# A change to a kernel

A Trainium2 kernel in raw Bass. Each change is traced through the code before it is run; then its result is given, and at the end why.

## The inputs

From the reference program:

~~~python
D_MODEL = 1024
BATCH = 1
SEQ = 1024
DEPTH = 1
DEC_BATCH = 8
DEC_SEQ = 1
PAST_LEN = 256
PAGE_SIZE = 128
N_HEADS = 8
HEAD_DIM = 64
ATT_WIDTH = N_HEADS * HEAD_DIM
IDX_HEADS = 4
IDX_DIM = 64
TOPK_MAX = 256
Q_BLOCK = 128
N_BUCKETS = 32
MAX_DISTANCE = 128
SSM_WIDTH = 512
GROUP = 16
N_GROUPS = SSM_WIDTH // GROUP
STATE_DIM = 64
DT_MIN = 0.001
DT_MAX = 0.1
D_FF = 4 * D_MODEL
CONV_W = 3
EPS = 1e-6
SPLITS = (ATT_WIDTH, ATT_WIDTH, ATT_WIDTH, IDX_HEADS * IDX_DIM, IDX_DIM, IDX_HEADS, SSM_WIDTH, D_MODEL, D_MODEL)
IN_WIDTH = sum(SPLITS)
kernel_name = "dsa_s5_gated_hybrid_step"
~~~

The reference program's inputs, by name, type and shape:

~~~text
x_prompt: float32 [1, 1024, 1024]
x_sample: float32 [8, 1, 1024]
cache_k: float32 [1, 20, 128, 8, 64]
cache_v: float32 [1, 20, 128, 8, 64]
cache_kidx: float32 [1, 20, 128, 64]
state_ssm_re: float32 [1, 8, 32, 64]
state_ssm_im: float32 [1, 8, 32, 64]
state_conv: float32 [1, 8, 2, 8192]
page_table: int32 [8, 2]
rel_bias: float32 [32, 8]
w_in: float32 [1, 1024, 4420]
g_pre_mix: float32 [1, 1024]
g_post_mix: float32 [1, 1024]
lam_re: float32 [1, 32, 64]
lam_im: float32 [1, 32, 64]
log_dt: float32 [1, 32]
b_re: float32 [1, 32, 64, 16]
b_im: float32 [1, 32, 64, 16]
c_re: float32 [1, 32, 16, 64]
c_im: float32 [1, 32, 16, 64]
d_skip: float32 [1, 512]
w_glu: float32 [1, 512, 512]
b_glu: float32 [1, 512]
w_att_out: float32 [1, 512, 1024]
w_ssm_out: float32 [1, 512, 1024]
w_o: float32 [1, 1024, 1024]
g_pre_ffn: float32 [1, 1024]
g_post_ffn: float32 [1, 1024]
w_up: float32 [1, 1024, 8192]
conv_w: float32 [1, 3, 8192]
conv_b: float32 [1, 8192]
w_down: float32 [1, 4096, 1024]
~~~

## The kernel

This version passes the check below. Parts that the changes do not touch are left out, as marked.

~~~python
from collections import namedtuple
from contextlib import ExitStack
import itertools
import math
import numpy as np
import concourse.bass as bass
from concourse import mybir
ALU = mybir.AluOpType
ACT = mybir.ActivationFunctionType
AX = mybir.AxisListType
F32 = mybir.dt.float32
F32R = mybir.dt.float32r
I32 = mybir.dt.int32
P = 128
D = 1024
KD = D // P
NP = 1024
NS = 8
T = NP + NS
NT = NP // P
# ... lines 21 to 23 left out
H, HD = 8, 64
AW = H * HD
# ... lines 26 to 31 left out
SW, GC, NG, ST = 512, 16, 32, 64
L = 8
NC = NP // L
FF = 4096
# ... lines 36 to 42 left out
    pe.matmul(out, wh, xh, start=first, stop=False)
    pe.matmul(out, wh, xl, start=False, stop=False)
    return pe.matmul(out, wl, xh, start=False, stop=last)
def project(pe, ps, slot, wh, wl, xh, xl, kt, m=P, first=True, last=True, cs=range(3)):
# ... lines 47 to 52 left out
def thirds(ps, slot, m=P):
# ... lines 54 to 72 left out
class SsmParameters:
# ... lines 74 to 99 left out
    def load_small(self, sp, g):
        for q, src in enumerate((g.lam_re, g.lam_im)):
            for half in range(2):
                sp.dma_start(self.lam_st[:, q, half, :], src).then_inc(self.par_in, 16)
# ... lines 104 to 121 left out
        ps = g.ps
# ... lines 123 to 128 left out
        ps = g.ps
# ... lines 130 to 136 left out
        ps, steps = g.ps, [0]
# ... lines 138 to 242 left out
def phase_mix(nc, g):
    GB, NBATCH = 4, NG // 4
    US0 = 32
    with ExitStack() as ctx:
        sb = lambda n, s, d=F32: ctx.enter_context(nc.sbuf_tensor("j_" + n, s, d))
        ps, par = g.ps, g.par
# ... lines 249 to 253 left out
        wh = sb("wh", [P, 2, KD, P], F32R)
        wl = sb("wl", [P, 2, KD, P], F32R)
# ... lines 256 to 329 left out
        w_hi, w_lo, third_done, evac = (sem(s) for s in ("w_hi", "w_lo", "third_done", "evac"))
# ... lines 331 to 353 left out
        def pair(s):
            n = scores[s][2]
            return rel[:, s % 2, 0:2 * n].rearrange("p (h c) -> p h c", h=2)
# ... lines 357 to 368 left out
        def _(sp):
            def load_w(v):
                col, n, _ = units[v]
                if v >= 2:
                    sp.wait_ge(w_lo, v - 1)
# ... lines 374 to 427 left out
            for v in range(NU):
# ... lines 429 to 449 left out
                if v == 1:
                    par.load_large(sp, g)
                    for q, parts in enumerate(((g.state_re, g.state_im), (g.state_im, g.state_re))):
                        for half, src in enumerate(parts):
                            rows = src.rearrange("s g p -> (s g) p").rearrange("(t r) p -> r t p", r=P)
                            sp.dma_start(st[:, :, q, half * ST:(half + 1) * ST], rows).then_inc(st_in, 16)
# ... lines 456 to 491 left out
        def _(pool):
# ... lines 493 to 497 left out
            def low(v):
                s, n = v % 2, units[v][1]
                pool.wait_ge(w_hi, v + 1)
                pool.tensor_tensor(wl[:, s, :, 0:n], wst[:, s, :, 0:n], wh[:, s, :, 0:n].bitcast(F32),
                                   ALU.subtract).then_inc(w_lo, 1)
                pool.wait_ge(w_lo, v + 1)
# ... lines 504 to 568 left out
        def _(act):
            def high(v):
                s, n = v % 2, units[v][1]
                act.wait_ge(w_in[s], 16 * (v // 2 + 1))
                if v >= 2:
                    act.wait_ge(third_done, place_of[v - 2, 2] + 1)
                act.activation(wh[:, s, :, 0:n], wst[:, s, :, 0:n], ACT.Copy).then_inc(w_hi, 1)
            def relu(s):
# ... lines 577 to 580 left out
                act.activation(pair(s), ps[:, 6:8, 0:n], ACT.Relu).then_inc(rel_done, 1)
# ... lines 582 to 659 left out
            def gelu(b):
# ... lines 661 to 665 left out
                act.activation(ys, ps[0:NS, 5, 0:GB * GC], ACT.Gelu_apprx_tanh).then_inc(y_gelu, 1)
# ... lines 667 to 932 left out
        def _(pe):
            def third(v, c):
                s, n, t = v % 2, units[v][1], place_of[v, c]
                if c == 0:
                    pe.wait_ge(w_lo, v + 1)
# ... lines 938 to 1144 left out
def phase_attention(nc, g, mix_sems):
    with ExitStack() as ctx:
        sb = lambda n, s, d=F32: ctx.enter_context(nc.sbuf_tensor("t_" + n, s, d))
        ps, sem = g.ps, lambda n: g.sem("t_" + n)
        psf = ps[:, :, :].rearrange("p b c -> p (b c)")
        NLG = 4
        NPAIR = NT * H // 2
# ... lines 1152 to 1171 left out
        qm_ready, ix_turned, ix_copied, ix_w, ix_read, ix_done, ix_ready, ix_summed, ix_taken, ix_step = (
            sem("ix_" + n) for n in ("qm_ready", "turned", "copied", "w", "read", "done", "ready", "summed",
# ... lines 1174 to 1192 left out
        def half(n, e, f):
            js = blocks(n, f)
            return pt[:, n % 2, e, js[0] * P:(js[-1] + 1) * P], ps[:, bank(turn_no[n, e, f]), 0:len(js) * P]
# ... lines 1196 to 1386 left out
        def _(pe):
# ... lines 1388 to 1420 left out
            def weigh(n):
# ... lines 1422 to 1431 left out
                for j in range(i + 1):
                    for e in range(2):
                        r, h = e * HD, 2 * m + e
                        mm = pe.matmul(y_cols(n)[r:r + HD, :], vv[:, j, h * HD:(h + 1) * HD],
                                       pt[:, n % 2, e, j * P:(j + 1) * P], start=(j == 0), stop=(j == i),
                                       skip_group_check=True)
                mm.then_inc(y_done, 1)
            def index_turn(half):
                if half == 0:
                    pe.wait_ge(kx_in, 16 * 2 * NS)
                for m in range(2):
                    for q in range(2):
                        b = 4 * half + 2 * m
                        mm = pe.transpose(ps[:, 1 + 2 * half, (2 * m + q) * P:(2 * m + q + 1) * P],
# ... lines 1446 to 1458 left out
            for n in range(NPAIR + 2):
                if n == 4 * NT // 2:
                    pe.wait_ge(ix_taken, 1)
                if n < NPAIR:
# ... lines 1463 to 1465 left out
                if 1 <= n < NPAIR + 1:
# ... lines 1467 to 1471 left out
                elif n == IX + 2:
                    index_scores()
                elif n == IX + 4:
                    index_sum()
def phase_late(nc, g):
    BH = NS * H
    NTH = 3 * 4
    with ExitStack() as ctx:
        sb = lambda n, s, d=F32: ctx.enter_context(nc.sbuf_tensor("a_" + n, s, d))
        ps, sem = g.ps, lambda n: g.sem("a_" + n)
        gT, wst = g.gT, g.w_glu_st
        wh, wl = sb("wh", [P, 4, SW], F32R), sb("wl", [P, 4, SW], F32R)
        with ExitStack() as after_gate:
            late_v = after_gate.enter_context(nc.sbuf_tensor("a_late_v", [P, 4, 2, AW], F32))
        xh, xl = sb("xh", [P, 4, T], F32R), sb("xl", [P, 4, T], F32R)
# ... lines 1487 to 1489 left out
        qs, ks, vs = (sb(n, [NS, AW]) for n in ("qs", "ks", "vs"))
# ... lines 1491 to 1507 left out
        w_hi, w_lo, x_hi, x_lo, third, sig, gated, y_hi, y_lo = (
            sem(n) for n in ("w_hi", "w_lo", "x_hi", "x_lo", "third", "sig", "gated", "y_hi", "y_lo"))
        zero, picked, setup, one_set, q_hi, q_lo = (sem(n) for n in ("zero", "picked", "setup", "one_set", "q_hi", "q_lo"))
# ... lines 1511 to 1521 left out
        def _(sp):
            for dst, src in ((qs, g.d_qs), (ks, g.k_sample), (vs, g.v_sample)):
# ... lines 1524 to 1545 left out
        def _(pool):
# ... lines 1547 to 1555 left out
            def w_low(m):
                cs = slice(m * P, (m + 1) * P)
                pool.wait_ge(w_hi, m + 1)
                pool.tensor_tensor(wl[:, :, cs], wst[:, :, cs], wh[:, :, cs].bitcast(F32), ALU.subtract).then_inc(w_lo, 1)
# ... lines 1560 to 1566 left out
            pool.memset(pT[:, :], 0.0).then_inc(zero, 1)
            pool.wait_ge(w_lo, 4)
            pool.wait_ge(msk_done, 1)
            y_low(0)
            g.mw.low(pool, 0)
            y_low(1)
            g.mw.low(pool, 1)
# ... lines 1574 to 1576 left out
        def _(act):
            def w_high(m):
                cs = slice(m * P, (m + 1) * P)
                act.activation(wh[:, :, cs], wst[:, :, cs], ACT.Copy).then_inc(w_hi, 1)
            def x_high(c):
                cs = slice(c * CH, (c + 1) * CH)
                act.activation(xh[:, :, cs], gT[:, :, cs], ACT.Copy).then_inc(x_hi, 1)
# ... lines 1584 to 1601 left out
            for t in range(NTH):
# ... lines 1603 to 1605 left out
                if t in (5, 8):
                    g.mw.high(act, (t - 5) // 3)
# ... lines 1608 to 1613 left out
            act.wait_ge(zero, 1)
# ... lines 1615 to 1619 left out
        def _(dve):
# ... lines 1621 to 1625 left out
            def x_low(c):
                cs = slice(c * CH, (c + 1) * CH)
                dve.wait_ge(x_hi, c + 1)
                dve.tensor_tensor(xl[:, :, cs], gT[:, :, cs], xh[:, :, cs].bitcast(F32), ALU.subtract).then_inc(x_lo, 1)
# ... lines 1630 to 1639 left out
            def gate(m):
                dve.wait_ge(sig, 3 * m + 3)
                dve.tensor_tensor(sg[:, m % 2, :], sg[:, m % 2, :], gT[:, m, :], ALU.mult).then_inc(gated, 1)
# ... lines 1643 to 1652 left out
            gate(0)
            key_dots(2)
            key_dots(3)
            gate(1)
            step(dve.tensor_tensor(ks[:, :], ks[:, :], qs[:, :], ALU.mult))
            dve.tensor_reduce(self8[:, :], ks[:, :].rearrange("p (h c) -> p h c", h=H), AX.X, ALU.add).then_inc(self_ready, 1)
            key_dots(4)
            key_dots(5)
            gate(2)
# ... lines 1662 to 1665 left out
            gate(3)
# ... lines 1667 to 1692 left out
        def _(pe):
# ... lines 1694 to 1701 left out
            def glu(t):
# ... lines 1703 to 1705 left out
                pe.wait_ge(w_lo, m + 1)
                pe.wait_ge(x_lo, c + 1)
                for k in range(4):
                    for n, (w, x) in enumerate(((wh, xh), (wh, xl), (wl, xh))):
# ... lines 1710 to 1725 left out
            for k in range(3):
                pe.wait_ge(y_lo, k + 1)
                if k == 0:
                    pe.wait_ge(g.mw.w_lo, 1)
# ... lines 1730 to 1734 left out
            pe.wait_ge(g.mw.w_lo, 2)
# ... lines 1736 to 1748 left out
            pe.matmul(ps[0:BH, 7, :], psT[:, :], vs[:, :], start=True, stop=False, skip_group_check=True)
            for b in range(NS):
                pe.wait_ge(v_in[b], 32)
                for q in range(2):
                    o = q * NS * BH + b * BH
                    mm = pe.matmul(ps[q * BH:(q + 1) * BH, 7, :], pT[:, o:o + BH], v_page(b, q),
                                   start=(b == 0 and q == 1), stop=(b == NS - 1), skip_group_check=True)
# ... lines 1756 to 1762 left out
FT = 2 * FF // P
NPAIR = FF // P
NDOWN = NPAIR // 2
HB = T // 4
class MergeWeights:
    def __init__(self, nc, stack, sem):
        sb = lambda n, d=F32: stack.enter_context(nc.sbuf_tensor("m_" + n, [P, 2, 8, P], d, side="right"))
        self.wst, self.wh, self.wl = sb("wst"), sb("wh", F32R), sb("wl", F32R)
        self.part = stack.enter_context(nc.sbuf_tensor("m_part", [P, T], F32, side="right"))
        self.w_in = [sem(f"m_w_in{i}") for i in range(2)]
        self.w_hi, self.w_lo = sem("m_w_hi"), sem("m_w_lo")
    def load(self, sp, g, m):
        wa = g.w_att_out.rearrange("(k p) n -> p k n", p=P)
        wb = g.w_ssm_out.rearrange("(k p) n -> p k n", p=P)
        s, cs = m % 2, slice(m * P, (m + 1) * P)
        sp.dma_start(self.wst[:, s, 0:4, :], wa[:, :, cs]).then_inc(self.w_in[s], 16)
        sp.dma_start(self.wst[:, s, 4:8, :], wb[:, :, cs]).then_inc(self.w_in[s], 16)
    def high(self, act, m):
        act.wait_ge(self.w_in[m % 2], 32 * (m // 2 + 1))
        act.activation(self.wh[:, m % 2, :, :], self.wst[:, m % 2, :, :], ACT.Copy).then_inc(self.w_hi, 1)
    def low(self, pool, m):
        s = m % 2
        pool.wait_ge(self.w_hi, m + 1)
        pool.tensor_tensor(self.wl[:, s, :, :], self.wst[:, s, :, :], self.wh[:, s, :, :].bitcast(F32),
                           ALU.subtract).then_inc(self.w_lo, 1)
    def ssm_part(self, pe, g, m, k):
        wh, wl = self.wh[:, m, 4 + k, :], self.wl[:, m, 4 + k, :]
        for c in range(3):
            cs = slice(c * CH, (c + 1) * CH)
            for n, (w, x) in enumerate(((wh, g.ys_h), (wh, g.ys_l), (wl, g.ys_h))):
                mm = pe.matmul(g.ps[:, 3 * m + c, 0:CH], w, x[:, k, cs], start=(k == 0 and n == 0), stop=(k == 3 and n == 2))
        return mm
class OutWeights:
    def __init__(self, nc, g, sem):
        first = g.base + 92160
        self.wh = [nc.alloc_sbuf_tensor_at(f"o_wh{k}", [P, D], F32R, offset=first + k * 8 * D) for k in range(KD)]
        self.wl = [nc.alloc_sbuf_tensor_at(f"o_wl{k}", [P, D], F32R, offset=first + k * 8 * D + 4 * D) for k in range(KD)]
# ... lines 1800 to 1806 left out
    def high(self, act, k):
        n, count = self.landed(k)
        act.wait_ge(self.loaded[n], count)
        act.activation(self.wh[k][:, :], self.raw[k][:, :], ACT.Copy).then_inc(self.hi, 1)
    def low(self, pool, k):
        pool.wait_ge(self.hi, k + 1)
        pool.tensor_tensor(self.wl[k][:, :], self.raw[k][:, :], self.wh[k][:, :].bitcast(F32), ALU.subtract).then_inc(self.lo, 1)
Stage = namedtuple("Stage", "sync gpsimd scalar vector tensor")
def merge_stage(nc, g, ctx):
    sb = lambda n, s, d=F32: ctx.enter_context(nc.sbuf_tensor("m_" + n, s, d))
    ps, sem = g.ps, lambda n: g.sem("m_" + n)
    wst, wh, wl = g.mw.wst, g.mw.wh, g.mw.wl
# ... lines 1819 to 1821 left out
    w_hi, w_lo = g.mw.w_hi, g.mw.w_lo
# ... lines 1823 to 1835 left out
    def sync(sp):
        for m in range(8):
            s = m % 2
            if m >= 2:
                sp.wait_ge(w_lo, m - 1)
# ... lines 1841 to 1858 left out
        sp.wait_ge(w_lo, 8)
# ... lines 1860 to 1866 left out
    def gpsimd(pool):
        for m in range(2, 8):
            g.mw.low(pool, m)
        for k in range(KD):
            g.ow.low(pool, k)
    def scalar(act):
        for m in range(9):
            if 2 <= m < 8:
                act.wait_ge(done, done_no(m - 2, 1))
                g.mw.high(act, m)
            if m == 8:
                for k in range(3):
                    g.ow.high(act, k)
# ... lines 1880 to 1917 left out
    def tensor(pe):
        for m in range(8):
            s = m % 2
            pe.wait_ge(w_lo, m + 1)
            for q, (xh, xl) in enumerate(((g.ya_h, g.ya_l), (g.ys_h, g.ys_l))):
# ... lines 1923 to 1936 left out
                project(pe, ps, q, wh[:, s, 4 * q:4 * q + 4, :], wl[:, s, 4 * q:4 * q + 4, :], xh, xl, 4).then_inc(done, 1)
    return Stage(sync, gpsimd, scalar, vector, tensor)
def last_stages(nc, g):
    ps, sem = g.ps, lambda n: g.sem("f_" + n)
    def at(name, offset, shape, dt=F32):
        return nc.alloc_sbuf_tensor_at("f_" + name, shape, dt, offset=g.base + offset)
    W = 4 * P
    OP = 4 * 2 * HB * 4
    wh_o, wl_o = g.ow.wh, g.ow.wl
# ... lines 1946 to 1949 left out
    th, tl = ([at(f"{n}{i}", r + i * OP, [P, 2, 4, HB], F32R) for i in range(3)] for n, r in (("th", 66048), ("tl", 142432)))
    ss, var, std, rstd = (at(n, 90816 + 64 * i, [P, 9]) for i, n in enumerate(("ss", "var", "std", "rstd")))
    gcol, ones = at("gcol", 91072, [P, KD]), at("ones", 91136, [P, 1])
    wst = [at(f"wst{e}", r, [P, 2, 2 * W]) for e, r in enumerate((91232, 134240))]
    sums = at("sums", 99424, [P, 3, W])
    wh, wl = at("wh", 105568, [P, 7, W], F32R), at("wl", 119904, [P, 7, W], F32R)
    up = at("up", 167200, [P, 2, 2 + T])
    RX = 176224
    x32 = at("x32", RX, [P, KD, T])
    acc, keep, kept = at("acc", RX, [P, 2, T]), at("keep", RX + 8256, [P, 10, FT]), at("kept", RX + 10816, [FT, 10, P])
# ... lines 1960 to 1970 left out
    total = acc[:, 0, :]
    psf = ps[:, :, :].rearrange("p b c -> p (b c)")
    halves = lambda ap: ap.rearrange("p k (i s t) -> p k i s t", i=2, s=2)
    x32v, xhv, xlv = halves(x32[:, :, :]), halves(g.xT_h[:, :, :]), halves(g.xT_l[:, :, :])
    B = [[x32v[:, 4 * (n // 2):4 * (n // 2) + 4, i, n % 2, :] for n in range(4)] for i in range(2)]
    def turned_parts(n, i):
        if n == 1:
            return B[i][0], xhv[:, 0:4, i, 1, :], xlv[:, 0:4, i, 1, :]
        return B[i][{2: 3, 3: 1, 4: 2}[n]], th[n - 2][:, i, :, :], tl[n - 2][:, i, :, :]
    upv = [up[:, r, 2:2 + T].rearrange("p (i s t) -> p i s t", i=2, s=2) for r in range(2)]
    w_in = [sem(f"w_in{i}") for i in range(2)]
    summed, w_hi, w_lo, t_sum, t_hi, t_lo, zero = (
        sem(n) for n in ("summed", "w_hi", "w_lo", "t_sum", "t_hi", "t_lo", "zero"))
    prod_done, cp, cadd, tap0, tap0s, tap1, conv, gelu, gprod, kept_cols, g_out = (
        sem(n) for n in ("prod_done", "cp", "cadd", "tap0", "tap0s", "tap1", "conv", "gelu", "gprod", "kept_cols", "g_out"))
# ... lines 1986 to 1988 left out
    x2_in, y_out = sem("x2_in"), sem("y_out")
    k_turned, k_copied, conv_out = sem("k_turned"), sem("k_copied"), sem("conv_out")
    x_in_o, x2_out = [sem(f"x_in_o{i}") for i in range(2)], [sem(f"x2_out{i}") for i in range(2)]
# ... lines 1992 to 1998 stand in the diff
    def turn_banks(i):
# ... lines 2000 to 2008 stand in the diff
    def part(o, e):
        if o in (0, 5):
            return wst[e][:, 0, (o // 5) * W:(o // 5 + 1) * W]
# ... lines 2012 to 2021 stand in the diff
        return bass.ds(j + r * (FT // 2), 1)
    def tile_cols(i):
        b = (0, 6, 2)[i % 3] * BANK
# ... lines 2025 to 2032 left out
    def bank(o, e):
        return {0: 2 * e, 2: 2 * e, 4: 2 * e, 6: 2 * e, 1: 4, 3: 4, 5: 6}[o]
    def chunks(o, e):
# ... lines 2036 to 2050 stand in the diff
        def store(j):
            sp.wait_ge(gprod, j + 1)
            sp.dma_start(g.d_prod[bass.ds(j, 1), :, :].rearrange("a p t -> p (a t)"), acc[:, 0, :]).then_inc(g_out, 16)
        def load_down(d, h):
            if after(d, 2):
                sp.wait_ge(w_lo, UP_W + d - 1)
            k = d // 2 if isinstance(d, int) else None
            sp.dma_start(dwst[:, h, :, :], down_v[:, 2 * k:2 * k + 2, h * W:(h + 1) * W]).then_inc(w_in[h], 16)
        def load_prod(m):
            if m >= 4:
                sp.wait_ge(t_lo, 8 + m - 3)
# ... lines 2062 to 2069 left out
        for i, (t0, n) in enumerate(tiles):
# ... lines 2071 to 2083 left out
        load(3, 1)
        with sp.Fori(0, (NPAIR - 4) // 2) as j:
            for e in range(2):
                store(j * 2 + (1 + e))
# ... lines 2088 to 2094 stand in the diff
        load_down(1, 1)
        sp.wait_ge(prod_done, 7 * LASTP + 6)
        load_prod(2)
        load_prod(3)
# ... lines 2099 to 2112 left out
        for i, (t0, n) in enumerate(TILES):
            sp.wait_ge(gprod, UP_G + i + 1)
# ... lines 2115 to 2118 left out
    def gpsimd(pool):
        def keep_cols(j):
            pool.wait_ge(cadd, j * 3 + 2)
            for r in range(2):
# ... lines 2123 to 2143 stand in the diff
                           bias=g.cw[:, 3, channel(j, r)]).then_inc(tap0, 1)
        def high_down(d):
            act.wait_ge(w_in[d % 2], 16 * NPAIR + 16 * (d // 2 + 1))
            if d >= 2:
                act.wait_ge(prod_done, UP_P + d * 4 - 4)
            else:
                act.wait_ge(prod_done, 7 * LASTP + 4)
            act.activation(dwh[:, d % 2, :, :], dwst[:, d % 2, :, :], ACT.Copy).then_inc(w_hi, 1)
        def high_prod(m):
            it = m // 2
            act.wait_ge(g_in[m % 4], 16 * (m // 4 + 1))
            if it >= 3:
                act.wait_ge(prod_done, UP_P + it * 8 - 16)
            else:
                act.wait_ge(prod_done, 7 * LASTP + 3 + 2 * it)
            act.activation(gh[it % 3][:, m % 2, :], staged(m), ACT.Copy).then_inc(t_hi, 1)
# ... lines 2160 to 2172 stand in the diff
            act.wait_ge(kept_cols, j * 2)
            act.activation(upv[0][:, :, 0, :], chunks(0, e), ACT.Copy).then_inc(cp, 1)
            if more:
                high(j + 1, 0, 1 - e)
# ... lines 2177 to 2188 stand in the diff
                high_prod(1)
                high_down(0)
            act.wait_ge(cadd, j * 3 + 3)
            act.wait_ge(g_out, j * 16)
            first_tap(j, 0)
            second_row(j, e)
            if not more:
                high_down(1)
            gate(j)
# ... lines 2198 to 2234 stand in the diff
            c = 2 * i + q
            if c:
                act.wait_ge(sq_o, c)
            act.activation(junk[0:n, :], z[0:n, i % 2, :], ACT.Square, accum_out=st[0:n, q, 0, i:i + 1]).then_inc(sq_o, 1)
# ... lines 2239 to 2243 left out
        def raw_x(i):
            t0, n = tiles[i]
            act.activation(x32[:, :, t0:t0 + n], turn_banks(i)[:, :, 0:n], ACT.Copy).then_inc(raw_done, 1)
        for k in range(3, KD):
            g.ow.high(act, k)
        for i in range(9):
# ... lines 2250 to 2254 left out
            act.activation(z[0:n, i % 2, :], psf[0:n, (i % LEAD) * 1024:(i % LEAD) * 1024 + D], ACT.Copy).then_inc(z_done, 1)
            act.wait_ge(z_done, i + 1)
            square(i, 0)
            if i == 7:
                act.wait_ge(w_free, 4)
                high(0, 0, 0)
                high(0, 5, 0)
            if i == 8:
                act.wait_ge(turned_o, 8)
                raw_x(7)
                high_x(7)
            act.wait_ge(x2_done, i + 1)
            square(i, 1)
            if 1 <= i < 8:
                act.wait_ge(turned_o, i)
# ... lines 2270 to 2279 stand in the diff
        with act.Fori(0, (NPAIR - 4) // 2) as j:
            for e in range(2):
                pair(j * 2 + (2 + e), e)
        pair(NPAIR - 2, 0)
        pair(LASTP, 1, more=False)
# ... lines 2285 to 2298 left out
        act.wait_ge(conv, FT)
        act.wait_ge(g_out, 16 * NPAIR)
        act.wait_ge(x2_in, 16 * 10)
        for m in range(KD - 1):
            act.wait_ge(cadd, UP_C + (NDOWN - 1) * 8 + m + 1)
# ... lines 2304 to 2309 left out
        for c in range(3):
            act.wait_ge(cadd, UP_C + NDOWN * 8 + c)
            cs = slice(c * CH, (c + 1) * CH)
            act.activation(squares[:, m % 2, cs], fT[:, m, cs], ACT.Square).then_inc(sq_done, 1)
        for c in range(3):
            cs = slice(c * CH, (c + 1) * CH)
            act.activation(fT[:, m, cs], fT[:, m, cs], ACT.Copy, scale=gcol[:, m:m + 1]).then_inc(scaled, 1)
        act.wait_ge(ss_copied, 2)
        act.activation(std[:, :], var[:, :], ACT.Sqrt).then_inc(std_done, 1)
    def vector(dve):
        def turned_sum(n, i):
# ... lines 2321 to 2343 stand in the diff
            dve.tensor_tensor(wl[:, o, :], part(o, e), wh[:, o, :].bitcast(F32), ALU.subtract).then_inc(w_lo, 1)
        def taps(j, r):
            dve.wait_ge(tap0, j * 2 + (r + 1))
            dve.tensor_copy(acc[:, r, NP:T], g.conv0[:, channel(j, r), :].rearrange("p a b -> p (a b)")).then_inc(tap0s, 1)
            dve.scalar_tensor_tensor(out=acc[:, r, 0:NP], in0=up[:, r, 1:1 + NP], scalar=g.cw[:, 1, channel(j, r)],
                                     in1=acc[:, r, 0:NP], op0=ALU.mult, op1=ALU.add).then_inc(tap1, 1)
            dve.wait_ge(tap0s, j * 2 + (r + 1))
            dve.wait_ge(tap1, j * 2 + (r + 1))
            dve.scalar_tensor_tensor(out=acc[:, r, :], in0=up[:, r, 2:2 + T], scalar=g.cw[:, 2, channel(j, r)],
                                     in1=acc[:, r, :], op0=ALU.mult, op1=ALU.add).then_inc(conv, 1)
        def finish(j):
            dve.wait_ge(gelu, j + 1)
            dve.wait_ge(conv, j * 2 + 2)
            dve.tensor_tensor(acc[:, 0, :], acc[:, 0, :], acc[:, 1, :], ALU.mult).then_inc(gprod, 1)
        def combine(j, o, e, r, s, copied):
            dve.wait_ge(prod_done, no(j, o))
            dve.wait_ge(cp, j * 4 + copied)
            dve.tensor_tensor(upv[r][:, :, s, :], chunks(o, e), upv[r][:, :, s, :], ALU.add).then_inc(cadd, 1)
        def pair(j, e, more=True, deeper=True):
            taps(j - 1, 1)
            finish(j - 1)
            low(j, 6, e)
            if more:
                low(j + 1, 0, 1 - e)
                low(j + 1, 1, 1 - e)
            combine(j, 3, e, 0, 1, 3)
            if more:
                low(j + 1, 2, 1 - e)
                low(j + 1, 3, 1 - e)
            combine(j, 4, e, 1, 1, 2)
            if more:
                low(j + 1, 4, 1 - e)
            else:
                low_prod(0)
                low_prod(1)
                low_down(0)
            combine(j, 5, e, 0, 0, 1)
            if more:
                low(j + 1, 5, 1 - e)
# ... lines 2383 to 2417 stand in the diff
            dve.wait_ge(sq_o, c + 1)
            dve.tensor_scalar(st[0:n, q, 1, i:i + 1], st[0:n, q, 0, i:i + 1], 1.0 / D, EPS, ALU.mult, ALU.add).then_inc(var_o, 1)
            dve.wait_ge(std_o, c + 1)
            newton_rstd(dve, st[0:n, q, 3, i:i + 1], st[0:n, q, 2, i:i + 1], st[0:n, q, 1, i:i + 1], r_done, 5 * c)
        def low_x(i):
            t0, n = tiles[i]
            dve.wait_ge(hi_done, i + 1)
            dve.tensor_tensor(g.xT_l[:, :, t0:t0 + n], turn_banks(i)[:, :, 0:n], g.xT_h[:, :, t0:t0 + n].bitcast(F32),
                              ALU.subtract).then_inc(lo_done, 1)
        def out_tiles():
            dve.wait_ge(gains_in, 32)
# ... lines 2429 to 2434 stand in the diff
                dve.wait_ge(zs_done, i + 1)
                dve.wait_ge(x_in_o[i % 2], 16 * (i // 2 + 1))
                dve.tensor_tensor(zi, zi, x[0:n, i % 2, :], ALU.add).then_inc(x2_done, 1)
                dve.wait_ge(x2_done, i + 1)
                if i == 6:
                    dve.wait_ge(raw_done, 5)
                    turned_sum(1, 0)
                if i == 7:
                    dve.wait_ge(w_free, 6)
                    low(0, 0, 0)
                    low(0, 5, 0)
                if i == 8:
                    low_x(7)
# ... lines 2448 to 2451 left out
                                         op0=ALU.mult, op1=ALU.mult).then_inc(xn_done, 1)
                if 1 <= i < 8:
                    low_x(i - 1)
# ... lines 2455 to 2464 stand in the diff
            p = (m // 2) % 3
            dve.tensor_tensor(gl[p][:, m % 2, :], staged(m), gh[p][:, m % 2, :].bitcast(F32), ALU.subtract).then_inc(t_lo, 1)
        def down(d):
            m = d % 8
            dve.wait_ge(prod_done, UP_P + d + 1)
            if d >= 8:
                dve.wait_ge(cadd, UP_C + d - 7)
            f = as_thirds(fT[:, m, :])
            if d < 8:
                dve.tensor_copy(f, thirds(psd, slot(m))).then_inc(cadd, 1)
            else:
                dve.tensor_tensor(f, thirds(psd, slot(m)), f, ALU.add).then_inc(cadd, 1)
        def low_down(d):
            dve.wait_ge(w_hi, UP_W + d + 1)
            dve.tensor_tensor(dwl[:, d % 2, :, :], dwst[:, d % 2, :, :], dwh[:, d % 2, :, :].bitcast(F32),
                              ALU.subtract).then_inc(w_lo, 1)
        def last_down(c):
            dve.wait_ge(prod_done, UP_P + NDOWN * 8 + c)
            dve.wait_ge(cadd, UP_C + (NDOWN - 1) * 8)
            f = fT[:, KD - 1, c * CH:(c + 1) * CH]
            dve.tensor_tensor(f, psd[:, 3 * slot(KD - 1) + c, 0:CH], f, ALU.add).then_inc(cadd, 1)
        def add_squares(m, c=None):
            dve.wait_ge(sq_done, m + 1 if c is None else KD + c)
            if m >= 2:
                dve.wait_ge(sum_done, m - 1)
            cs = slice(0, T) if c is None else slice(c * CH, (c + 1) * CH)
# ... lines 2491 to 2498 stand in the diff
        pair(NPAIR - 2, 0, deeper=False)
        pair(LASTP, 1, more=False, deeper=False)
        taps(LASTP, 1)
        down(0)
        low_down(1)
        finish(LASTP)
# ... lines 2505 to 2534 left out
        for i, (_, n) in enumerate(TILES):
            dve.wait_ge(ss_done, 1 + i + 1)
            dve.scalar_tensor_tensor(out=x2(i), in0=tile_cols(i), scalar=rstd[0:n, i:i + 1], in1=x2(i), op0=ALU.mult, op1=ALU.add).then_inc(gprod, 1)
    def tensor(pe):
# ... lines 2539 to 2544 left out
        def half(j, o, e, c):
            xh, xl = operand(o, xhv, th, c), operand(o, xlv, tl, c)
            b = bank(o, e)
            for k in range(4):
                ks = slice(k * P, (k + 1) * P)
                for n, (w, x_) in enumerate(((wh, xh), (wh, xl), (wl, xh))):
                    mm = pe.matmul(ps[:, b + c, 0:HB], w[:, o, ks], x_[:, k, :],
                                   start=(o in (0, 1, 5) and k == 0 and n == 0), stop=(k == 3 and n == 2),
# ... lines 2553 to 2559 stand in the diff
            if after(j, 2):
                pe.wait_ge(cp, j * 4 - 4)
            product(j, 0, e)
            pe.wait_ge(cadd, j * 3 - 2)
            product(j, 1, e)
            pe.wait_ge(cp, j * 4 + 1)
            product(j, 2, e)
            pe.wait_ge(cp, j * 4 + 2)
            product(j, 3, e)
            pe.wait_ge(cp, j * 4 + 3)
            product(j, 4, e)
            pe.wait_ge(cadd, j * 3)
            product(j, 5, e)
# ... lines 2573 to 2607 stand in the diff
                mm = pe.transpose(turn_banks(i)[:, k, 0:n], xn[0:n, i % 2, k * P:(k + 1) * P], g.ident[0:n, 0:n])
            mm.then_inc(turned_o, 1)
        PARTS = ((g.xT_h, wh_o), (g.xT_l, wh_o), (g.xT_h, wl_o))
        def out_products(i, k, parts):
            t0, n = tiles[i]
            for q in parts:
                x_, w = PARTS[q]
                for c in range(2):
                    mm = pe.matmul(ps[0:n, (i % LEAD) * 2 + c, :], x_[:, k, t0:t0 + n], w[k][:, c * BANK:(c + 1) * BANK],
                                   start=(k == 0 and q == 0), stop=(k == KD - 1 and q == 2))
            return mm
        def out_tiles():
# ... lines 2620 to 2632 left out
            for i in range(LEAD, 9):
                pe.wait_ge(z_done, i - 2)
                for k in range(KD):
# ... lines 2636 to 2638 left out
                    elif i == 8:
                        mm.then_inc(w_free, 1)
                    if (i, k) in during:
                        turn_x(during[i, k])
        def downs(it):
            p = it % 3
            pe.wait_ge(t_lo, 8 + it * 2 + 2)
            for m in range(8):
                d = it * 8 + m
                if m % 4 == 0:
                    pe.wait_ge(w_lo, UP_W + it * 2 + m // 4 + 1)
                if d >= 2:
                    pe.wait_ge(cadd, UP_C + d - 1)
                elif d == 1:
                    pe.wait_ge(cp, 4 * NPAIR)
                w3, l3 = (w[:, m // 4, :, (m % 4) * P:(m % 4 + 1) * P] for w in (dwh, dwl))
                if d < NDOWN * 8 - 1:
                    project(pe, psd, slot(m), w3, l3, gh[p], gl[p], 2).then_inc(prod_done, 1)
                else:
                    for c in range(3):
                        project(pe, psd, slot(m), w3, l3, gh[p], gl[p], 2, cs=(c,)).then_inc(prod_done, 1)
        def turn(i, ks):
            t0, n = TILES[i]
            for k in ks:
                mm = pe.transpose(tile_cols(i)[:, k * P:(k + 1) * P], fT[:, k, t0:t0 + n], g.ident[:, :])
            return mm
        def keep_turn(rs):
            for r in rs:
                mm = pe.transpose(ps[0:FT, 0 if r < 4 else 1, (r % 4) * P:(r % 4 + 1) * P], keep[:, r, :], g.ident[:, :])
# ... lines 2668 to 2674 stand in the diff
        pe.wait_ge(cadd, 3 * NPAIR)
        for it in range(NDOWN):
            if it == NDOWN - 3:
# ... lines 2678 to 2686 left out
        pe.wait_ge(cadd, UP_C + NDOWN * 8 - 1)
        turn(1, range(KD - 1))
        for c, part_tiles in enumerate(((0, 1), (2, 3, 4), (5, 6, 7, 8))):
# ... lines 2690 to 2695 left out
        pe.wait_ge(cadd, UP_C + NDOWN * 8 + 2)
        turn(0, (KD - 1,)).then_inc(ss_done, 1)
        turn(1, (KD - 1,)).then_inc(ss_done, 1)
        for i in range(2, 9):
            if i >= 3:
                pe.wait_ge(gprod, UP_G + i - 2)
# ... lines 2702 to 2790 left out
def build(nc, ins, outs):
# ... lines 2792 to 2800 left out
    g.d_prod = scratch("d_prod", (NPAIR, P, T))
# ... lines 2802 to 2809 left out
        g.ps = ctx.enter_context(nc.psum_tensor("ps", [P, 8, BANK], F32))
# ... lines 2811 to 2891 left out
~~~

## The check

Each version is built for the chip and then run in the instruction-level simulator with its race detector on. The run must end, and the outputs must be finite and agree with the reference within bounds. A version can fail by a data race, a semaphore race, a deadlock, NaN or inf, wrong values, a read of memory that it has not written, or a refusal by the build. The simulator fills memory that was never written with NaN and refuses most reads of bytes that still belong to an earlier tile. The race detector takes semaphore waits and drains, with what follows from them, as order. Queue order serves between TensorE's matmuls and transposes, except in the row-tile case below; on another engine it does not order a compute instruction's write after an earlier compute instruction's read, whatever the distance. It also counts as data races, when nothing orders them, two engines on one PSUM bank and 32-partition quadrant, reads included; two matmuls from different row tiles of one tiling mode into one bank and quadrant; and two Pool instructions in which different Q7 cores both read or both write the same 16 partitions, the cores being counted from each operand's start partition. A wait on an engine's compute instruction covers its earlier compute instructions. Most reads of SBUF or PSUM bytes last written under another tensor's name are refused, padding included.

## Change 1, to the kernel above

~~~diff
--- before.py
+++ after.py
@@ -1992,7 +1992,8 @@
     gains_in, done, z_done, sq_o, var_o, std_o, r_done, zs_done, x2_done, xn_done, turned_o, hi_done, raw_done, lo_done, w_free = (
         sem(n) for n in ("gains_in", "done", "z_done", "sq_o", "var_o", "std_o", "r_done", "zs_done", "x2_done", "xn_done",
                          "turned_o", "hi_done", "raw_done", "lo_done", "w_free"))
-    UP_W, UP_P, UP_C, UP_G = 7 * NPAIR, 7 * NPAIR, 3 * NPAIR, NPAIR
+    LESS = 3
+    UP_W, UP_P, UP_C, UP_G = 7 * NPAIR - LESS, 7 * NPAIR, 3 * NPAIR, NPAIR
     LEAD, SAM = 3, 5
     order = [0, 1, 2, 3, 4, NT, 5, 6, 7]
     tiles = [TILES[j] for j in order]
@@ -2000,9 +2001,8 @@
         return psf[:, (6 if i < 7 else 2) * BANK:(8 if i < 7 else 4) * BANK].rearrange("p (k t) -> p k t", k=KD)
     def rows(i):
         return tiles[i][1]
-    T_ORDER = [(1, 0), (3, 0), (2, 0), (1, 1), (3, 1), (2, 1), (4, 0), (4, 1)]
-    T_SPLIT = [(1, 0), (1, 1), (2, 0), (2, 1), (3, 0), (3, 1), (4, 0), (4, 1)]
-    T_HIGH = [(1, 0), (2, 0), (1, 1), (2, 1), (3, 0), (3, 1), (4, 0), (4, 1)]
+    T_SUM = [(1, 0), (3, 0), (2, 0), (1, 1), (3, 1), (2, 1), (4, 0), (4, 1)]
+    T_SPLIT = [(1, 0), (3, 0), (3, 1), (2, 0), (1, 1), (2, 1), (4, 0), (4, 1)]
     up_v = g.w_up.rearrange("(k p) n -> p k n", p=P)
     down_v = g.w_down.rearrange("(k p) n -> p k n", p=P)
     LASTP = NPAIR - 1
@@ -2012,10 +2012,18 @@
         if o in (4, 6):
             return wst[e][:, 1, (o - 4) // 2 * W:((o - 4) // 2 + 1) * W]
         return sums[:, o - 1, :]
+    PARTS_0 = (0, 5, 4, 6)
+    ORDER_1, HIGH_1 = (0, 1, 5, 2, 3, 4, 6), (1, 0, 5, 2, 3, 4, 6)
     def no(j, o):
         if isinstance(j, int) and j == 0:
-            return (1, 3, 4, 5, 6, 2, 7)[o]
+            return (6, 1, 1, 1, 7, 6, 7)[o]
+        if isinstance(j, int) and j == 1:
+            return 7 + ORDER_1.index(o) + 1
         return j * 7 + (o + 1)
+    def no_lo(j, o):
+        if isinstance(j, int) and j < 2:
+            return 4 + ORDER_1.index(o) + 1 if j else PARTS_0.index(o) + 1
+        return j * 7 + (o + 1 - LESS)
     def columns(j, r):
         return bass.ds(j * P + r * FF, P)
     def channel(j, r):
@@ -2036,15 +2044,16 @@
         b = bank(o, e)
         return ps[:, b:b + 2, 0:HB]
     def no_hi(j, o):
-        if isinstance(j, int) and j == 0:
-            return (1, 4, 5, 6, 7, 2, 3)[o]
-        return j * 7 + (o + 1)
+        return 4 + HIGH_1.index(o) + 1 if isinstance(j, int) and j == 1 else no_lo(j, o)
+    def quarter(r, s, i):
+        return ps[:, {(0, 0, 0): 0, (0, 1, 0): 1, (1, 0, 0): 6, (1, 1, 0): 7, (0, 0, 1): 4, (1, 0, 1): 5, (0, 1, 1): 0,
+                      (1, 1, 1): 1}[r, s, i], 0:HB]
     def after(j, n):
         return not isinstance(j, int) or j >= n
     def sync(sp):
         def load(j, e):
             if after(j, 2):
-                sp.wait_ge(w_lo, j * 7 - 7)
+                sp.wait_ge(w_lo, j * 7 - 10)
             for r in range(2):
                 sp.dma_start(wst[e][:, r, :].rearrange("p (k n) -> p k n", k=KD),
                              up_v[:, :, columns(j, r)]).then_inc(w_in[e], 16)
@@ -2088,7 +2097,7 @@
                 load(j * 2 + (4 + e), e)
         for j in range(NPAIR - 3, NPAIR - 1):
             store(j)
-        sp.wait_ge(w_lo, 7 * NPAIR)
+        sp.wait_ge(w_lo, UP_W)
         load_prod(0)
         load_prod(1)
         load_down(0, 0)
@@ -2123,21 +2132,28 @@
                 pool.tensor_copy(keep[:, :, channel(j, r)], up[:, r, NP:NP + 10].unsqueeze(2)).then_inc(kept_cols, 1)
         pool.wait_ge(xn_done, 9)
         pool.memset(up[:, :, 0:2], 0.0).then_inc(zero, 1)
-        with pool.Fori(0, NPAIR // 2) as j:
+        pool.wait_ge(t_lo, 5)
+        pool.wait_ge(cp, 4)
+        pool.wait_ge(cadd, 3)
+        keep_cols(0)
+        keep_cols(1)
+        with pool.Fori(0, NPAIR // 2 - 1) as j:
             for e in range(2):
-                keep_cols(j * 2 + e)
+                keep_cols(j * 2 + (2 + e))
     def scalar(act):
         def high(j, o, e):
-            if o in (0, 5, 6):
+            if o in (0, 5, 6) or not after(j, 1):
                 act.wait_ge(w_in[e], j * 16 + (32 - 16 * e))
             else:
-                act.wait_ge(summed, j * 4 + o)
+                act.wait_ge(summed, j * 4 + (o - 4))
             if after(j, 1):
                 act.wait_ge(prod_done, no(j - 1, o))
             act.activation(wh[:, o, :], part(o, e), ACT.Copy).then_inc(w_hi, 1)
         def turned_high(n, i):
             src, big, _ = turned_parts(n, i)
-            act.wait_ge(t_sum, T_ORDER.index((n, i)) + 1)
+            act.wait_ge(t_sum, T_SUM.index((n, i)) + 1)
+            if n == 1:
+                act.wait_ge(prod_done, (3, 7)[i])
             act.activation(big, src, ACT.Copy).then_inc(t_hi, 1)
         def first_tap(j, r):
             act.activation(acc[:, r, 0:NP], up[:, r, 0:NP], ACT.Identity, scale=g.cw[:, 0, channel(j, r)],
@@ -2160,13 +2176,15 @@
         def second_row(j, e):
             act.wait_ge(prod_done, no(j, 6))
             act.activation(upv[1][:, :, 0, :], chunks(6, e), ACT.Copy).then_inc(cp, 1)
+        def gelu_of(j):
+            act.wait_ge(conv, j * 2 + 1)
+            act.activation(acc[:, 0, :], acc[:, 0, :], ACT.Gelu_apprx_tanh).then_inc(gelu, 1)
         def gate(j):
             act.wait_ge(cp, j * 4 + 4)
             if after(j, 1):
                 act.wait_ge(gprod, j)
             first_tap(j, 1)
-            act.wait_ge(conv, j * 2 + 1)
-            act.activation(acc[:, 0, :], acc[:, 0, :], ACT.Gelu_apprx_tanh).then_inc(gelu, 1)
+            gelu_of(j)
         def pair(j, e, more=True):
             act.wait_ge(prod_done, no(j, 0))
             act.wait_ge(conv, j * 2 - 1)
@@ -2177,12 +2195,12 @@
             act.wait_ge(prod_done, no(j, 1))
             act.wait_ge(conv, j * 2)
             act.activation(upv[1][:, :, 1, :], chunks(1, e), ACT.Copy).then_inc(cp, 1)
-            if more:
+            if more and after(j, 2):
                 high(j + 1, 1, 1 - e)
             act.wait_ge(prod_done, no(j, 2))
             act.activation(upv[0][:, :, 1, :], chunks(2, e), ACT.Copy).then_inc(cp, 1)
             if more:
-                for o in range(2, 6):
+                for o in range(2 if after(j, 2) else 1, 6):
                     high(j + 1, o, 1 - e)
             else:
                 high_prod(0)
@@ -2198,37 +2216,42 @@
             if more:
                 high(j + 1, 6, 1 - e)
         def first_pair():
-            high(0, 1, 0)
+            def quarter_copy(r, s, i, n):
+                act.wait_ge(prod_done, n)
+                return act.activation(upv[r][:, i, s, :], quarter(r, s, i), ACT.Copy)
+            quarter_copy(0, 0, 0, 1).then_inc(cp, 1)
+            quarter_copy(0, 1, 0, 2).then_inc(cp, 1)
+            turned_high(1, 0)
+            act.wait_ge(lo_done, 9)
+            raw_x(8)
+            turned_high(3, 0)
+            quarter_copy(1, 0, 0, 3)
+            quarter_copy(1, 1, 0, 3).then_inc(cp, 1)
+            high(1, 1, 1)
+            turned_high(3, 1)
+            quarter_copy(0, 0, 1, 4).then_inc(cadd, 1)
+            quarter_copy(1, 0, 1, 5).then_inc(cadd, 1)
             act.wait_ge(x2_out[0], 16 * 5)
             act.wait_ge(x2_out[1], 16 * 4)
             turned_high(2, 0)
-            act.wait_ge(lo_done, 9)
+            quarter_copy(0, 1, 1, 6).then_inc(cadd, 1)
+            high(1, 0, 1)
             turned_high(1, 1)
-            act.wait_ge(prod_done, no(0, 0))
-            act.activation(upv[0][:, :, 0, :], chunks(0, 0), ACT.Copy).then_inc(cp, 1)
-            high(0, 2, 0)
+            quarter_copy(1, 1, 1, 7).then_inc(cp, 1)
+            high(1, 5, 1)
+            high(1, 2, 1)
+            act.wait_ge(zero, 1)
+            act.wait_ge(t_lo, 5)
+            act.wait_ge(cp, 4)
+            act.wait_ge(cadd, 3)
+            first_tap(0, 0)
+            first_tap(0, 1)
             turned_high(2, 1)
-            act.wait_ge(prod_done, no(0, 1))
-            act.activation(upv[1][:, :, 1, :], chunks(1, 0), ACT.Copy).then_inc(cp, 1)
-            high(0, 3, 0)
-            turned_high(3, 0)
-            turned_high(3, 1)
-            high(0, 4, 0)
-            act.wait_ge(prod_done, no(0, 2))
-            act.activation(upv[0][:, :, 1, :], chunks(2, 0), ACT.Copy).then_inc(cp, 1)
+            high(1, 3, 1)
+            high(1, 4, 1)
             turned_high(4, 0)
             turned_high(4, 1)
-            high(1, 0, 1)
-            high(1, 1, 1)
-            act.wait_ge(zero, 1)
-            act.wait_ge(t_lo, 8)
-            for o in range(2, 5):
-                high(1, o, 1)
-            act.wait_ge(cadd, 3)
-            first_tap(0, 0)
-            second_row(0, 0)
-            high(1, 5, 1)
-            gate(0)
+            gelu_of(0)
             high(1, 6, 1)
         def square(i, q):
             n = rows(i)
@@ -2270,10 +2293,9 @@
                 raw_x(i - 1)
                 high_x(i - 1)
             if i == 7:
-                turned_high(1, 0)
-        high(0, 6, 0)
+                high(0, 4, 0)
+                high(0, 6, 0)
         act.wait_ge(turned_o, 9)
-        raw_x(8)
         high_x(8)
         first_pair()
         pair(1, 1)
@@ -2321,23 +2343,23 @@
             b11, b12, b21, b22 = B[i]
             out, a, b = {1: (b11, b12, b11), 3: (b12, b22, b12), 2: (b22, b22, b11), 4: (b21, b21, b22)}[n]
             if n != 1:
-                dve.wait_ge(t_sum, T_ORDER.index((n, i)) if n != 4 else T_ORDER.index((2, i)) + 1)
+                dve.wait_ge(t_sum, T_SUM.index((n, i)))
             dve.tensor_tensor(out, a, b, ALU.subtract).then_inc(t_sum, 1)
         def add_parts(j, e):
             dve.wait_ge(w_in[e], j * 16 + (32 - 16 * e))
-            if after(j, 1):
-                dve.wait_ge(w_lo, j * 7 - 2)
+            if after(j, 2):
+                dve.wait_ge(w_lo, j * 7 - 5)
             a11, a12 = part(0, e), part(5, e)
             a21, a22 = part(4, e), part(6, e)
             dve.tensor_tensor(sums[:, 0, :], a21, a22, ALU.add).then_inc(summed, 1)
-            dve.wait_ge(summed, j * 4 + 1)
+            dve.wait_ge(summed, j * 4 - 3)
             dve.tensor_tensor(sums[:, 1, :], sums[:, 0, :], a11, ALU.subtract).then_inc(summed, 1)
-            dve.wait_ge(summed, j * 4 + 2)
+            dve.wait_ge(summed, j * 4 - 2)
             dve.tensor_tensor(sums[:, 2, :], a12, sums[:, 1, :], ALU.subtract).then_inc(summed, 1)
             dve.tensor_tensor(a21, a11, a21, ALU.subtract).then_inc(summed, 1)
         def turned_low(n, i):
             src, big, small = turned_parts(n, i)
-            dve.wait_ge(t_hi, T_HIGH.index((n, i)) + 1)
+            dve.wait_ge(t_hi, T_SPLIT.index((n, i)) + 1)
             dve.tensor_tensor(small, src, big.bitcast(F32), ALU.subtract).then_inc(t_lo, 1)
         def low(j, o, e):
             dve.wait_ge(w_hi, no_hi(j, o))
@@ -2383,35 +2405,42 @@
             taps(j, 0)
             if deeper:
                 add_parts(j + 2, e)
-        def first_pair():
-            low(0, 1, 0)
+        def first_pairs():
+            add_parts(1, 1)
+            low_x(8)
+            turned_low(1, 0)
+            dve.wait_ge(raw_done, 9)
+            turned_sum(1, 1)
             turned_sum(3, 1)
-            turned_sum(2, 1)
-            turned_low(1, 0)
-            turned_low(1, 1)
-            turned_low(2, 0)
-            low(0, 2, 0)
-            turned_low(2, 1)
-            low(0, 3, 0)
-            turned_sum(4, 0)
             turned_low(3, 0)
             turned_low(3, 1)
-            low(0, 4, 0)
+            low(1, 0, 1)
+            turned_low(2, 0)
+            turned_low(1, 1)
+            low(1, 1, 1)
+            turned_sum(2, 1)
+            low(1, 5, 1)
+            taps(0, 0)
+            turned_low(2, 1)
+            low(1, 2, 1)
+            taps(0, 1)
+            low(1, 3, 1)
+            turned_sum(4, 0)
             turned_sum(4, 1)
-            combine(0, 3, 0, 0, 1, 3)
+            low(1, 4, 1)
             turned_low(4, 0)
+            combine(1, 3, 1, 0, 1, 3)
             turned_low(4, 1)
-            combine(0, 4, 0, 1, 1, 2)
-            low(0, 6, 0)
-            low(1, 0, 1)
-            add_parts(1, 1)
-            low(1, 1, 1)
-            combine(0, 5, 0, 0, 0, 1)
-            for o in range(2, 5):
-                low(1, o, 1)
-            taps(0, 0)
-            low(1, 5, 1)
+            low(1, 6, 1)
+            combine(1, 4, 1, 1, 1, 2)
+            finish(0)
+            low(2, 0, 0)
             add_parts(2, 0)
+            combine(1, 5, 1, 0, 0, 1)
+            for o in range(1, 6):
+                low(2, o, 0)
+            taps(1, 0)
+            add_parts(3, 1)
         def norm(i, q):
             n = rows(i)
             c = 2 * i + q
@@ -2429,6 +2458,9 @@
             for i in range(9):
                 n = rows(i)
                 zi = z[0:n, i % 2, :]
+                if i == 8:
+                    low(0, 4, 0)
+                    low(0, 6, 0)
                 norm(i, 0)
                 dve.scalar_tensor_tensor(out=zi, in0=zi, scalar=st[0:n, 0, 3, i:i + 1], in1=gpost[0:n, :],
                                          op0=ALU.mult, op1=ALU.mult).then_inc(zs_done, 1)
@@ -2455,10 +2487,6 @@
                 if i == 6:
                     turned_sum(3, 0)
                     turned_sum(2, 0)
-            add_parts(0, 0)
-            dve.wait_ge(raw_done, 9)
-            turned_sum(1, 1)
-            low_x(8)
             dve.wait_ge(done, 9)
         def low_prod(m):
             dve.wait_ge(t_hi, 8 + m + 1)
@@ -2491,8 +2519,7 @@
             other = squares[:, 0, :] if m == 1 else total[:, cs]
             dve.tensor_tensor(total[:, cs], squares[:, m % 2, cs], other, ALU.add).then_inc(sum_done, 1)
         out_tiles()
-        first_pair()
-        pair(1, 1)
+        first_pairs()
         with dve.Fori(0, (NPAIR - 4) // 2) as j:
             for e in range(2):
                 pair(j * 2 + (2 + e), e)
@@ -2553,7 +2580,7 @@
                                    skip_group_check=True)
             return mm
         def product(j, o, e):
-            pe.wait_ge(w_lo, no(j, o))
+            pe.wait_ge(w_lo, no_lo(j, o))
             half(j, o, e, 0)
             half(j, o, e, 1).then_inc(prod_done, 1)
         def pair(j, e):
@@ -2573,35 +2600,58 @@
             pe.wait_ge(cadd, j * 3 + 2)
             product(j, 6, e)
         def first_pair():
-            pe.wait_ge(w_lo, no(0, 0))
-            half(0, 0, 0, 0)
-            pe.wait_ge(w_lo, no(0, 5))
+            def quarter_product(r, s, i):
+                for o, k0 in ((4 * r, 0), (5 + r, 4)):
+                    for k in range(4):
+                        ks = slice(k * P, (k + 1) * P)
+                        xh, xl = xhv[:, k0 + k, i, s, :], xlv[:, k0 + k, i, s, :]
+                        for n, (w, x_) in enumerate(((wh, xh), (wh, xl), (wl, xh))):
+                            mm = pe.matmul(quarter(r, s, i), w[:, o, ks], x_, start=(k0 + k == 0 and n == 0),
+                                           stop=(k0 + k == 7 and n == 2), skip_group_check=True)
+                return mm
+            pe.wait_ge(z_done, 7)
+            pe.wait_ge(w_lo, no_lo(0, 5))
+            quarter_product(0, 0, 0).then_inc(prod_done, 1)
+            turn_x(7)
+            quarter_product(0, 1, 0).then_inc(prod_done, 1)
+            pe.wait_ge(w_lo, no_lo(0, 6))
             pe.wait_ge(lo_done, 7)
             pe.wait_ge(raw_done, 7)
-            half(0, 5, 0, 0)
-            turn_x(7)
-            pe.wait_ge(lo_done, 8)
-            half(0, 0, 0, 1).then_inc(prod_done, 1)
-            half(0, 5, 0, 1).then_inc(prod_done, 1)
+            quarter_product(1, 0, 0)
+            quarter_product(1, 1, 0).then_inc(prod_done, 1)
             turn_x(8)
-            pe.wait_ge(t_lo, 2)
-            product(0, 1, 0)
+            pe.wait_ge(z_done, 9)
+            quarter_product(0, 0, 1).then_inc(prod_done, 1)
+            quarter_product(1, 0, 1).then_inc(prod_done, 1)
+            pe.wait_ge(lo_done, 9)
             pe.wait_ge(cp, 1)
-            pe.wait_ge(t_lo, 4)
-            product(0, 2, 0)
+            quarter_product(0, 1, 1).then_inc(prod_done, 1)
             pe.wait_ge(cp, 2)
-            pe.wait_ge(lo_done, 9)
-            product(0, 3, 0)
+            quarter_product(1, 1, 1).then_inc(prod_done, 1)
+        def second_pair():
+            pe.wait_ge(raw_done, 9)
+            product(1, 0, 1)
+            pe.wait_ge(cadd, 2)
+            pe.wait_ge(t_lo, T_SPLIT.index((1, 1)) + 1)
+            product(1, 1, 1)
             pe.wait_ge(cp, 3)
-            pe.wait_ge(t_lo, 6)
-            product(0, 4, 0)
-            pe.wait_ge(cadd, 2)
+            product(1, 5, 1)
+            pe.wait_ge(cp, 5)
+            pe.wait_ge(t_lo, T_SPLIT.index((2, 1)) + 1)
+            product(1, 2, 1)
+            pe.wait_ge(cp, 6)
+            product(1, 3, 1)
+            pe.wait_ge(cp, 7)
+            product(1, 4, 1)
+            pe.wait_ge(cadd, 5)
             pe.wait_ge(t_lo, 8)
-            product(0, 6, 0)
+            product(1, 6, 1)
         def turn_x(i):
             n = rows(i)
             pe.wait_ge(xn_done, i + 1)
-            if i:
+            if i == 7:
+                pe.wait_ge(z_done, 8)
+            elif i:
                 pe.wait_ge(lo_done, i)
                 pe.wait_ge(raw_done, i)
             for k in range(KD):
@@ -2668,7 +2718,7 @@
             mm.then_inc(k_turned, 1)
         out_tiles()
         first_pair()
-        pair(1, 1)
+        second_pair()
         with pe.Fori(0, (NPAIR - 2) // 2) as j:
             for e in range(2):
                 pair(j * 2 + (2 + e), e)
~~~

### Trace

**Step 1. Hunks in order.**
- Constants: `LESS = 3`, so `UP_W` becomes `7 * NPAIR - 3`.
- `T_SUM` replaces `T_ORDER`. `T_SPLIT` now serves both high and low halves.
- `no`, new `no_lo` and `no_hi`: count tables for pairs 0 and 1. New `quarter` uses banks 0, 1, 4, 5, 6, 7.
- sync: `load` and `load_prod` thresholds on `w_lo`.
- gpsimd: `keep_cols(0)` and `keep_cols(1)` leave the loop, behind `t_lo` 5, `cp` 4 and `cadd` 3. The loop starts at pair 2.
- scalar: `high` waits, `turned_high` wait on `prod_done`, `gelu_of`, a new `first_pair`, `raw_x(8)` moved, `high(0,4,0)` and `high(0,6,0)` at i = 7.
- vector: `summed` counts, new `first_pairs`, `low(0,4,0)` and `low(0,6,0)` at i = 8.
- tensor: pair 0 becomes eight direct quarter products, plus `second_pair` and a `turn_x(7)` wait.

**Step 2. Do the `w_hi` and `w_lo` counts agree?** DVE issues lows 0, 5, 4, 6 for pair 0, matching `PARTS_0`, then 0, 1, 5, 2, 3, 4, 6 for pair 1, matching `ORDER_1`. That is 11 = 7·2 − 3. ACT issues 0, 5, 4, 6, then 1, 0, 5, 2, 3, 4, 6, matching `HIGH_1`. For pair 2, ACT gives `high(2,0,0)`, skips o = 1 through `after(j, 2)`, then runs `range(1, 6)`, then 6. Both sequences rise by o from there. `load(2, 0)` waits for `w_lo` 4, all parts of pair 0. The general `j * 7 - 10` at j = 3 is 11, the end of pair 1. The counts hold.

**Step 3. `summed`.** `add_parts(1, 1)` now makes 1 to 4, with inner waits `j*4 - 3` = 1 and `j*4 - 2` = 2. `high(1, 1, 1)` waits for 1 and `high(1, 4, 1)` for 4. `high(2, 1, 0)` waits for 5, the first of `add_parts(2, 0)`. In `add_parts(2, 0)`, `w_lo >= 9` protects nothing of pair 1 beyond its lows on parts 1, 2 and 3: the order gives 0→5, 1→6, 5→7, 2→8, 3→9. The sums are therefore free.

**Step 4. `prod_done`.** The quarters increment at (0,0,0) 1, (0,1,0) 2, (1,1,0) 3, (0,0,1) 4, (1,0,1) 5, (0,1,1) 6, (1,1,1) 7. Slots 0 and 5 of `wh` are last read at 6, and 4 and 6 at 7; `no(0, o)` returns exactly those. `turned_high(1, i)` overwrites `xhv[:, 0:4, i, 1, :]` and waits for 3 or 7, after the quarters of that half. That overwrite is guarded.

**Step 5. Banks.** `quarter(0,0,0)` uses bank 0, and `z_done` 7 frees tile 6's banks 0 and 1. `turn_x(7)` uses banks 2 and 3, freed by `z_done` 8. Banks 6 and 7 are freed by `lo_done` 7 and `raw_done` 7. Banks 4 and 5 are freed by `z_done` 9. The reuse of bank 0 waits for `cp` 1 and of bank 1 for `cp` 2. In `second_pair`, product 0 takes banks 0 and 1 of e = 1, that is `bank(0,1)` = 2 and 3, after `raw_done` 9. ACT's `raw_x(8)` waits for `lo_done` 9, so DVE and ACT do not meet there. Product 1 takes banks 4 and 5 after `cadd` 2, when both quarter copies are done. Product 5 takes 6 and 7 after `cp` 3, which covers both copies there.

**Step 6. `cp` and `cadd` totals.** ACT gives `cp` four and `cadd` three. DVE's first `cadd` is `combine(1, 3, ...)`, which waits for `cp` 7, later on ACT than the three. The two writers of `cadd` are ordered.

**Step 7. Do the early weight halves overwrite out weights?** `wh` slots 4 and 6 lie at 113760 to 115808 and 117856 to 119904, inside o-weights k = 2 and 3 (up to 124928). `w_free` 4 covers them. `wl` slot 6 runs to 134240, inside k = 5, and DVE waited for `w_free` 6 at i = 7. Covered.

**Step 8. Could the tile-8 path deadlock?** ACT at i = 8 waits for `turned_o` 8. PE reaches `turn_x(7)` after `w_lo` 2, given by DVE at i = 7. `w_lo` 4 needs highs issued at the end of ACT's i = 7. `lo_done` 9 needs `high_x(8)`, which precedes `first_pair` on ACT. No cycle appears.

**Step 9. What does the first write to `acc` overlay?** `x32` and `acc` both sit at `RX`. `x32` has T = 1032 floats per k, so `acc[:, 0, :]` covers `x32[:, 0, :]` and `acc[:, 1, :]` covers `x32[:, 1, :]`. `keep` at RX + 8256 covers k = 2, columns 0 to 639. Every reader of blocks b11 and b12 (k 0 to 3) must finish before `first_tap(0, 0)` or `keep_cols(0)`. Previously ACT's guard was `act.wait_ge(t_lo, 8)`; now it is `t_lo` 5.

The splits with sources in k 0 to 3 are n = 1 and n = 3. In `T_SPLIT` the first five are (1,0), (3,0), (3,1), (2,0), (1,1), so `t_lo` 5 covers those splits. The sums read `x32` too. For n = 2, `(b22, b22, b11)` reads b11; for i = 1 that is `x32[:, 0:4, 516:774]`.

**Step 10. Where is `turned_sum(2, 1)`?** DVE order in `first_pairs` is `turned_low(2, 0)`, `turned_low(1, 1)` (the fifth `t_lo`), `low(1, 1, 1)`, `turned_sum(2, 1)`. The read comes after the increment that ACT waits for. `turned_sum(4, ·)` reads only b21 and b22, k 4 to 7, and does no harm.

Does another ACT wait cover it? Before `first_tap(0, 0)`, ACT has waited for `prod_done` 7, `summed` 2, `w_in[1]`, `zero`, `t_lo` 5, `cp` 4 and `cadd` 3. The last two are its own increments. `prod_done` 7 comes from quarters that need no `t_sum`. The wait for `t_sum` 6 is in `turned_high(2, 1)`, which follows both taps. `zero` from Pool depends on `xn_done` 9. None reaches `turned_sum(2, 1)`.

So ACT writes `acc[:, 0, 0:1024]`, covering x32 k = 0 columns 516 to 773, while DVE's read of those bytes is unordered with it. `first_tap(0, 1)` does the same for k = 1.

**Step 11. Pool.** `keep_cols(0)` also waits for `cadd` 2, `cp` 4, `cadd` 3 and `t_lo` 5. It writes `keep[:, 9, 0]` at float 576 of x32 k = 2, inside 516 to 773. This is the same missing order against the same read.

**Step 12. Other early writes.** Six of the eight quarter copies into `up`, and `turned_high(3, 0)` into `th[1]`, now precede the `x2_out` waits. The lines placing z, x and xn are left out, so nothing is concluded from them.

**Step 13. Weighing.** Counts, banks and weight slots close. The unordered pair in steps 9 to 11 rests on printed addresses and printed waits, and is present on every schedule. If ACT should win, the values would be wrong as well, but the race detector should report the pair first. The forecast is a data race between ACT's first tap (or Pool's keep copy) and DVE's `turned_sum(2, 1)`.

Verdict before the run: it fails with a data race (chance of passing: 7 in 100).

### Result

The version failed with a data race.

~~~text
RaceCondition: Single-core race (core 0)
WRITE(f_acc_10647) without proper synchronization with prior op READ(f_x32_10646) which is DVE instruction #1503, but this WRITE is only synchronized with DVE instructions through #1501.
Prior Instruction I-12398 : DVE TensorTensor wait:S[f_t_sum]>=5 out=[dt.float32@f_x32_10646_set+4902:[[8256, 128], [1032, 4], [1, 258]]] in=[dt.float32@f_x32_10646_set+4902:[[8256, 128], [1032, 4], [1, 258]], dt.float32@f_x32_10646_set+516:[[8256, 128], [1032, 4], [1, 258]]] op=AluOpType.subtract  update:S[f_t_sum]++1
Current Instruction I-11380 : ACT Activation wait:S[f_cadd]>=3 out=[dt.float32@f_acc_10647_set:[[2064, 128], [1, 1024]]] in=[dt.float32@f_up_10645_set:[[2068, 128], [1, 1024]], dt.float32@g_cw_set+192:[[256, 128], [1, 1]], dt.float32@g_cw_set:[[256, 128], [1, 1]], 0] func=ActivationFunctionType.Identity  update:S[f_tap0]++1
~~~

## Trying a fix

Step 10 found it: DVE #1503, I-12398, is `turned_sum(2, 1)` reading `f_x32` from 516; ACT I-11380 is `first_tap(0, 0)`. #1501 is the fifth `t_lo`. Reading before `turned_low(1, 1)` brings that sum under `t_lo` 5, curing step 11's Pool write too.

~~~diff
--- before.py
+++ after.py
@@ -2417,7 +2417,7 @@
             low(1, 0, 1)
             turned_low(2, 0)
+            turned_sum(2, 1)
             turned_low(1, 1)
             low(1, 1, 1)
-            turned_sum(2, 1)
             low(1, 5, 1)
             taps(0, 0)
~~~

The existing `t_lo` 5 waits of ACT and Pool now follow the b11 read. The sum waits only for `t_sum` 5, which `turned_sum(3, 1)` already supplies, and the `T_SUM` and `T_SPLIT` orders stay, so no count or deadlock changes. It writes only b22, which no pending split reads first. The risk left is a hidden fault in unprinted placements, such as `up` or `th` written before the `x2_out` waits. Chance of passing: 77 in 100.

The patched version passed the check.

The run confirms that, with the sum issued first, the existing `t_lo` 5 waits order it before ACT's taps and Pool's copies (the patched version was not run on a chip). It cures the fault: the order is real, and nothing of the change is taken back. What it gives up: the fifth `t_lo`, and so `product(1, 1, 1)`, now also waits for the sum. The risk in unprinted placements did not show.

## Why change 1 failed

The deciding rule is in the task's check: semaphore waits give order across engines, and a wait on an engine's compute instruction covers its earlier compute instructions, not later ones. Before the change, ACT waited for `t_lo` 8, and Pool's `cadd` 2 came from a DVE combine issued after the sum. The Trainium skill's overview calls unsynchronised access by independent engines a real hazard. A chip could thus compute b22 - b11 from tap results, depending on timing (not run).

The trace in hindsight. The trace's forecast was right. Steps 9 and 10 decided it, and both hold in that: the shared `RX`, and `turned_sum(2, 1)` issued after the fifth `t_lo`. Step 10's list of ACT waits omits `t_sum` 5, from `turned_high(3, 1)`, the nearest miss: the sum is the sixth, so the conclusion stands.

Step 11's Pool conflict is not named by the message. It follows from the same printed waits and addresses, and the one move covers it too, though no run tested it alone. Step 12 left the early `up` and `th` writes open because the placements of z, x and xn are left out; the patched version keeps those writes and passes. Its pass likewise bears out the counts, banks and absence of deadlock in steps 2 to 8, for the simulator only.

To carry over. When a wait before writing an overlaid buffer is lowered (here `t_lo` 8 to 5), list every reader of the old tensor's bytes, the sums as well as the splits, and check that each is ordered before the write: it is a compute instruction that its engine issues no later than the compute instruction whose increment is now waited for, or another wait or a drain covers it.
